# A change to a kernel

A Trainium2 kernel in raw Bass. Each change is traced through the code before it is run; then its result is given, and at the end why.

## The inputs

From the reference program:

~~~python
D_MODEL = 1024
BATCH = 1
SEQ = 256
DEPTH = 2
GRID_W = 64
CTX_LEN = 256
N_EVEN = (DEPTH + 1) // 2
N_ODD = DEPTH // 2
MIX_WIDTH = D_MODEL
DA_HEADS = 4
DA_DK = 64
DA_DV = 2 * DA_DK
MLA_HEADS = 4
MLA_NOPE = 128
MLA_ROPE = 64
MLA_V = 128
MLA_Q_LORA = 256
MLA_KV_LORA = 128
EV_IN = 3 * DA_HEADS * 2 * DA_DK + MLA_Q_LORA + MLA_KV_LORA + MLA_ROPE
NA_HEADS = 16
NA_DH = 64
NA_KH = 8
NA_KW = 16
D_FF = -(-8 * D_MODEL // (3 * 256)) * 256
ROPE_THETA = 10000.0
Q_BLOCK = 128
EPS = 1e-6
NEG_INF = -1e30
CHUNK = 64
PE_DIM = 256
M_HEADS = 4
M_DK = 256
M_DV = 256
M_QK = M_HEADS * M_DK
M_V = M_HEADS * M_DV
CONV_K = 4
R_HEADS = 4
R_DK = 256
R_DV = 512
R_QK = R_HEADS * R_DK
R_V = R_HEADS * R_DV
ROPE_BASE = 10000.0
D_FF_2 = 4 * D_MODEL
IN_SIZES = (M_QK, M_QK, M_V, M_V, M_HEADS, M_HEADS, R_QK, R_QK, R_V, R_V, D_MODEL, D_MODEL)
N_IN = M_QK * 2 + M_V * 2 + M_HEADS * 2 + R_QK * 2 + R_V * 2 + D_MODEL * 2
F_GATE_OFFSET = M_QK * 2 + M_V * 2 + M_HEADS
def setup_inputs(seed=0):
    out = dict(first_inputs(seed))
    for name, value in second_inputs(seed + 1).items():
        if name != "x":
            out[name + "_2"] = value
    return out
def setup_inputs(seed=0):
    import zlib
    import numpy as np
    out = dict(_drawn_inputs(seed))
    spreads = {}
    factors = {'da_q_g': 5.784,
     'da_k_g': 5.042,
     'da_lq1': 200.0,
     'da_lk1': 3.212,
     'da_lq2': 3.305,
     'mla_q_a_g': 8.0,
     'mla_kv_a_g': 5.48,
     'mla_q_g': 8.0,
     'mla_k_g': 8.0,
     'mla_kr_g': 8.0,
     'na_q_g': 8.0,
     'na_k_g': 8.0,
     'na_rpb': 5.832,
     'conv_b_2': 8.0,
     'm_norm_g_2': 3.234,
     'r_norm_g_2': 3.182,
     'b_ff2_2': 3.392,
     'norm3_g_2': 21.02,
     'b_ff1_2': 3.148}
    for name, (base, spread) in spreads.items():
        noise = np.random.default_rng([zlib.crc32(name.encode()), seed]).standard_normal(out[name].shape)
        drawn = base * np.exp(spread * noise) if base else spread * noise
        out[name] = __import__('jax').numpy.asarray(drawn.astype(out[name].dtype))
    for name, factor in factors.items():
        out[name] = (out[name] * factor).astype(out[name].dtype)
    return out
~~~

## The kernel

This version passes the check below. Parts that the changes do not touch are left out, as marked.

~~~python
import itertools
from contextlib import ExitStack
import numpy as np
import concourse.bass as bass
from concourse import mybir
ALU = mybir.AluOpType
ACT = mybir.ActivationFunctionType
F32 = mybir.dt.float32
F32R = mybir.dt.float32r
AX_X = mybir.AxisListType.X
P = 128
D = 1024
KD = D // P
SEQ = 256
TX = SEQ // P
GRID_W = 64
DA_H, DA_DK, DA_DV = 4, 64, 128
# ... lines 18 to 30 left out
KC = 4
CHUNK = KC * NC_
FF_PARTS = ((4, 4, 3), (11,))
MOD_PARTS = (((0, 1, 2, 3), (4, 5, 6, 7, 10, 11), (8, 9)), (tuple(range(12)),))
MOD_PACKS = [(0, (0, 1, 2, 3)), (0, (4, 5, 6, 7)), (0, (10, 11)), (0, (8, 9)),
# ... lines 36 to 58 left out
def tables():
# ... lines 60 to 66 left out
    half = DA_DK // 2
# ... lines 68 to 70 left out
    by_tile = ang.reshape(TX, P, 2, half // 2).transpose(1, 0, 2, 3)
# ... lines 72 to 86 left out
class Event:
    def __init__(self, sem, name, plan):
        self.sem, self.name, self.plan, self.count = sem, name, plan, 0
    def now(self, *step, by=1):
        self.count += by
        self.plan[(self.name, step)] = self.count
        return self.sem, by
    def after(self, *step):
        return self.sem, self.plan.get((self.name, step), 1)
    def alias(self, *step):
        self.plan[(self.name, step)] = self.count
# ... lines 98 to 103 left out
        for _ in range(2 if m < 3 else 1):
# ... lines 105 to 115 left out
def attention_units(v):
# ... lines 117 to 136 left out
    for pair in range(NA_H // 2):
        for t in range(TX):
            q = slice(t * P, (t + 1) * P)
            rows = [slice(64 * i, 64 * i + 64) for i in range(2)]
            heads = [slice((2 * pair + i) * NA_DH, (2 * pair + i + 1) * NA_DH) for i in range(2)]
# ... lines 142 to 146 left out
def build_program(nc, plan, ins, out):
    x_d, ctx_d, chunks_d, cols_d, rows_d, tabs_d, modb_d, rel_d, brows_d, bgate_d, wgate_d, nrows_d, pT_d = ins
    ctx = ExitStack()
    with ctx:
# ... lines 151 to 159 left out
        base = nc.sbuf_base - 4 * arena_floats
        cursor = [0]
        def place(name, n, dt=F32, at=None):
            start = cursor[0] if at is None else at
            if at is None:
                cursor[0] += -(-n // 8) * 8
            assert cursor[0] <= arena_floats, name
            return nc.alloc_sbuf_tensor_at(name, [P, n], dt, offset=base + 4 * start), start
        raw_, raw_at = place("raw", RING * CHUNK)
        wlo_, _ = place("w_lo", RING * CHUNK, F32R, raw_at)
# ... lines 170 to 175 stand in the diff
        X = X_[:, :].rearrange("p (w k t) -> p w k t", w=2, k=KD)
        xn_, xn_at = place("xn", 4 * D)
        xnr_, _ = place("xn_r", 4 * D, F32R, xn_at)
        G, g_at = place("G", 4096)
        G_r, _ = place("G_r", 4096, F32R, g_at)
        SCR, scr_at = place("SCR", 2048)
        SCR_r, _ = place("SCR_r", 2048, F32R, scr_at)
        colt = place("colt", ncols)[0]
        rowt = place("rowt", nrows)[0]
        gt = rowt[0:4, 0:1280].rearrange("p (a t) -> p a t", a=5)
        tabt = place("tabt", ntabs)[0]
        wgate = place("wgate", 128)[0]
        wgh = place("wgate_hi", 128, F32R)[0]
        wgl = place("wgate_lo", 128, F32R)[0]
        pT = place("pT", 512)[0]
        bias_ = place("bias_ring", 2 * NC_)[0]
# ... lines 192 to 194 left out
        stat = place("stat", 216)[0]
        small = place("small", 64)[0]
        bgate = place("bgate", 4)[0][0:4, :].rearrange("p (l g) -> p l g", l=2)
        n_big = 12288
        BIG, big_at = place("BIG", n_big)
        BIGR, _ = place("BIGR", n_big, F32R, big_at)
# ... lines 201 to 203 left out
        PS = ctx.enter_context(nc.psum_tensor("PS", [P, 8, 512], F32))
# ... lines 205 to 222 left out
        bigr = lambda a, n: BIGR[:, a:a + n]
# ... lines 224 to 245 left out
        probsT = {"da": SCR[:, 0:1024], "mla": SCR[:, 1024:2048], "na": X_[:, 2048:4096]}
# ... lines 247 to 250 left out
        v["nqT"] = pair_of((bigr(10240, 2048), SCR_r), 256, 8)
        v["nkT"] = pair_of((xhi_, G_r), 512, 8)
# ... lines 253 to 260 left out
        rqkT = big(4096, 4096).rearrange("p (c t) -> p c t", c=16)
        rv = big(8192, 4096).rearrange("p (t c) -> p t c", t=2)
        mv = free_a[:, 2048:4096].rearrange("p (t c) -> p t c", t=2)
        mo = free_b[:, 2048:4096].rearrange("p (t c) -> p t c", t=2)
        gm, gr = X_[:, 2048:4096].rearrange("p (t d) -> p t d", t=2), xn[:, 2:4, :]
        hm = [xn[:, t, :] for t in range(2)]
        hr = [free_a[:, 2048:4096], free_b[:, 2048:4096]]
        ymT = pair_of((bigr(4096, 2048), bigr(6144, 2048)), 256, 8)
# ... lines 269 to 274 stand in the diff
        pe_gate = SCR[:, 0:1024].rearrange("p (b s t) -> p b s t", b=2, s=2)
        cols_in = ev("cols_in")
        ident_in = ev("ident_in")
        tab_in, x_in, rel_in, wgate_in = ev("tab_in"), ev("x_in"), [ev("rel_in0"), ev("rel_in1")], ev("wgate_in")
        modb_in, nrows_in, pT_in = ev("modb_in"), ev("nrows_in"), ev("pT_in")
        w_in = [ev(f"w_in{i}") for i in range(RING)]
        bias_in = [ev(f"bias_in{i}") for i in range(2)]
        hi_ready, lo_ready = ev("hi_ready"), ev("lo_ready")
# ... lines 283 to 285 left out
        projected = ev("projected")
        stored = ev("stored")
# ... lines 288 to 291 left out
        copied_v, copied_s = ev("copied_v"), ev("copied_s")
# ... lines 293 to 295 left out
        scaled, full_ready, mods_ready = ev("scaled"), ev("full_ready"), ev("mods_ready")
# ... lines 297 to 304 left out
        unit_acted, qk_ready, qk_ready_act = ev("unit_acted"), ev("qk_ready"), ev("qk_ready_act")
# ... lines 306 to 310 left out
        hidden = ev("hidden")
        def gate(l, kind, k, who):
            return modc[l][:, kind * 8 + k, who:who + 1]
        def copy_plan():
            plan_ = {}
            def add(key, nb, tiles, dst, width=P, kind="plain"):
# ... lines 317 to 360 left out
        def _(pe):
            reader = {}
            state = {"c": 0, "b": 0, "m": 0, "unturned": None}
            split = []
            def claim(*banks):
                for b in banks:
                    if b in reader:
                        pe.wait_ge(*reader.pop(b))
# ... lines 369 to 374 left out
            def take_chunk(st, l, k_tiles=KC):
                c = state["c"]
                state["c"] += 1
                plan.setdefault(("first chunk", st, l), c)
                hi_slot = len(split) % HI_RING
                split.append(c)
                pe.wait_ge(*lo_ready.after(c))
                return c, tuple(a.rearrange("p (k n) -> p k n", k=k_tiles) for a in (w_hi[:, hi_slot, :], w_lo[:, c % RING, :]))
            def used(c):
                projected.alias("used", c)
            def ends(mm, c, st, l, j, g=0):
                mm.then_inc(*projected.now(st, l, j, g))
# ... lines 387 to 394 left out
            def project_tok(st, l, n, k_tiles, lhs, groups=1, freed=stored, n0=0, biased=False, need=None, between=None,
                            width=NC_, tiles_of=None, side=None, deep=None):
                deep = deep or range(-(-k_tiles // KC))
                for j in range(n0, n0 + n):
# ... lines 399 to 401 left out
                    for kg in deep:
                        if need and j == n0:
                            pe.wait_ge(*need(kg))
                        c, w = take_chunk(st, l)
                        by_tile = tiles_of and j == n0 and kg == 0
                        if by_tile:
                            claim(*(b for g in range(groups) for b in (2 * (g % 2), 2 * (g % 2) + 1)))
                            for kt in range(KC):
                                pe.wait_ge(*copied_v.after(tiles_of, kt))
                                for b in range(2 * groups):
                                    mm = product(PS[:, b, 0:width], lhs(kt, b), [a[:, kt, 0:width] for a in w], kt == 0, False)
                            mm.then_inc(*projected.now(("chunk", c)))
                        elif tiles_of and j == n0:
                            pe.wait_ge(*copied_v.after(tiles_of, KD - 1))
                        for g in range(0 if by_tile else groups):
# ... lines 417 to 426 left out
                            elif g == groups - 1:
                                mm.then_inc(*projected.now(("chunk", c)))
# ... lines 429 to 431 left out
            def project_feat(st, l, n, rhs, freed, width=256, k_tiles=KD, n0=0, need=None, between=None, tiles_of=None,
# ... lines 433 to 436 left out
                for j, kg in steps:
                    if need and j == n0:
                        pe.wait_ge(*need(kg))
                    c, w = take_chunk(st, l)
                    last = kg == (k_tiles - 1) // KC
                    by_tile = tiles_of and j == n0 and kg == 0
                    if by_tile:
                        claim(*(banks_of(width, j, i)[0] for i in range(4 // per)))
                        for kt in range(KC):
                            pe.wait_ge(*copied_v.after(tiles_of, kt))
                            for s in range(4):
                                bank, at = banks_of(width, j, s // per)[0], s % per * width
                                mm = product(PS[:, bank, at:at + width], [a[:, kt, s * P:(s + 1) * P] for a in w],
                                             [a[:, kt, :] for a in rhs], kt == 0 and at == 0, False, True)
                    elif tiles_of and j == n0:
                        pe.wait_ge(*copied_v.after(tiles_of, KD - 1))
                    for s in range(0 if by_tile else 4):
                        bank, at = banks_of(width, j if side is None else side, s // per)[0], s % per * width
                        if kg == 0 and at == 0:
                            claim(bank)
                        for kt in range(KC * kg, min(KC * kg + KC, k_tiles)):
                            mm = product(PS[:, bank, at:at + width], [a[:, kt - KC * kg, s * P:(s + 1) * P] for a in w],
                                         [a[:, kt, :] for a in rhs], kt == 0 and at == 0, kt == k_tiles - 1, True)
                        if last and at + width == 512:
                            mm.then_inc(*projected.now(st, l, j, s // per))
                            reader[bank] = freed(j, s // per)
                    if last:
                        plan[("last chunk", st, l, j)] = c
                    else:
                        mm.then_inc(*projected.now(("chunk", c)))
# ... lines 467 to 472 stand in the diff
                return lambda j, i: scaled.after(st, l, j)
            def sum_of_squares(key, tiles, columns=False):
                acc, n, b = sums[tiles][0], tiles * P, 7
                pe.wait_ge(*x_summed.after(key, KD - 1))
                claim(b)
                mm = pe.matmul(PS[:, b, 0:n], tab("ones"), acc, start=True, stop=True)
                if columns:
                    for t in range(2):
# ... lines 481 to 483 left out
                reader[b] = std_ready.after(key)
            def root_of_squares(key, tiles, bank=7):
                acc, n = sums[tiles][0], tiles * P
                pe.wait_ge(*x_summed.after(key, KD - 1))
                claim(bank)
                for t in range(tiles):
                    mm = pe.matmul(PS[:, bank, t:t + 1], acc[:, t * P:(t + 1) * P], tab("ones")[:, 0:1], start=True, stop=True)
                mm.then_inc(*sums_bc.now(key))
                pe.wait_ge(*rstd_diag.after(key))
                pe.matmul(PS[:, bank, 0:n], tab("ones"), sums[tiles][2][0], start=True, stop=True).then_inc(*rstd_bc.now(key))
                reader[bank] = scaled.after(key, KD - 1)
# ... lines 495 to 500 left out
            def at_steps(hooks):
                count = itertools.count()
# ... lines 503 to 507 left out
            def turn(key, nb, tiles, src, ready=None, b0=0):
                kind = copies[key][4]
                for b in range(b0, b0 + nb):
                    bank = turn_bank(key, b)
# ... lines 512 to 523 left out
            def turn_halves(key, nb, src):
                for b in range(nb):
                    bank = turn_bank(key, b)
# ... lines 527 to 533 left out
            def await_copies(key, nb):
                pe.wait_ge(*copied_v.after(key, (nb - 1) // 2 * 2))
                if nb > 1:
                    pe.wait_ge(*copied_s.after(key, nb // 2 * 2 - 1))
            def copied(key, n=KD):
                return lambda kg: copied_v.after(key, min(KC * kg + KC, n) - 1)
            def attend(at_start, at_step):
# ... lines 541 to 552 left out
                def turn_probs(ph, u):
                    _, b, _, slot = attention_banks(ph, u)
# ... lines 555 to 639 left out
            def mod_chunk():
# ... lines 641 to 647 left out
                i, last = MOD_PACKS[n][1].index(j), len(MOD_PACKS[n][1]) - 1
# ... lines 649 to 658 left out
                if i == last and kg == 1:
                    mm.then_inc(*projected.now("mod", n))
                    reader[b] = mod_rows.after(n)
                    state["unturned"] = n
                else:
                    mm.then_inc(*projected.now(("chunk", c)))
# ... lines 665 to 685 left out
            def even_mixer():
# ... lines 687 to 700 left out
                pe.wait_ge(*copied_v.after("mlac", 2))
                pe.wait_ge(*copied_s.after("mlac", 2))
# ... lines 703 to 714 left out
                pe.wait_ge(*copied_s.after("daq", 3))
                pe.wait_ge(*copied_s.after("dak", 3))
                def turn_latent():
# ... lines 718 to 720 left out
                    turn_halves("qr", 2, lambda b, t, half: heads[:, t, 2 * b + half, 128:192])
# ... lines 722 to 733 left out
                    if i in (29, 30, 31):
                        turn_y(2 * (i - 29), 2)
                attend(turn_latent, at_step)
                turn_y(6, 2)
            def swiglu(l, tiles):
                width = tiles * P
                between = None if l else mod_row
# ... lines 741 to 746 stand in the diff
                    last = part == len(FF_PARTS[l]) - 1
                    if l == 0 and last:
                        mod_end(1, 0)
                    project_feat("ffn_out", l, 2, ffT[l], n0=2 * part, k_tiles=2 * n, width=width,
                                 freed=updated("ffn_out", l), between=between if l or not last else None,
                                 need=lambda kg: hidden.after("ffn", l, 2 * n0 + min(KC * kg + KC, 2 * n) - 1))
                    n0 += n
                    tiles_of = None
            pe.wait_ge(*cond_ready.after())
            pe.wait_ge(*ident_in.after())
            for _ in range(4):
                mod_chunk()
            root_of_squares(("mix", 0), 4, 0)
            for _ in range(4):
# ... lines 761 to 763 left out
            project_feat("w_out", 0, 2, y4T, width=512, freed=updated("w_out", 0), need=copied("y0"), between=mod_row)
            mod_end(0, 2)
            root_of_squares(("ffn", 0), 4)
            swiglu(0, 4)
            root_of_squares(("mix", 1), 4)
            project_tok("od_q", 1, 2, KD, tokens(hT[4]), 1, tiles_of=("mix", 1))
# ... lines 770 to 773 left out
            pe.wait_ge(*copied_v.after("naq", 7))
            pe.wait_ge(*copied_v.after("nak", 7))
# ... lines 776 to 810 left out
            for l in range(2):
                lhs = tokens(hT[2])
                for j in range(4):
# ... lines 814 to 819 left out
                    if j == 0:
# ... lines 821 to 828 left out
                        mm.then_inc(*projected.now("gates", l, 0, 0))
# ... lines 830 to 875 left out
                need, between = copied(("n2", l)), after_two(("n2", l))
                for part in range(2):
                    project_feat("ff1", l, 4, hT[2], freed=evicted("ff1", l), n0=4 * part, need=need, between=between,
                                 crossed=part == 0)
                    need = between = None
                    for nb in range(2):
                        for kg in range(4):
                            if nb == 0:
                                pe.wait_ge(*hidden.after("ff1", l, 4 * part + kg, 0))
                            c, w = take_chunk("ff2", l)
                            for s in range(4):
                                bank, at = 4 + 2 * nb + s // 2, s % 2 * 256
# ... lines 888 to 893 left out
                                if part == 1 and kg == 3 and at:
                                    mm.then_inc(*projected.now("ff2", l, nb, s // 2))
# ... lines 896 to 898 left out
                            else:
                                mm.then_inc(*projected.now(("chunk", c)))
# ... lines 901 to 903 left out
                for b in range(4):
# ... lines 905 to 910 left out
                    mm.then_inc(*projected.now("w_pe", l, 0, b))
# ... lines 912 to 915 left out
                project_feat("pe_g", l, 2, hT_b, need=copied(("n3", l)),
                             freed=lambda j, i: scaled.after("pe_g", l, 2 * j + i))
# ... lines 918 to 920 left out
        def _(sp):
# ... lines 922 to 927 left out
            for c in range(1, n_chunks):
                if c == 2:
                    sp.dma_start(X[:, 0, :, :], x_d).then_inc(*x_in.now(by=16))
                    sp.dma_start(X[:, 1, :, :], ctx_d).then_inc(*x_in.now(by=16))
# ... lines 932 to 936 left out
                if c >= RING:
                    sp.wait_ge(*projected.after("used", c - RING))
                if c == first("w_out", 1) + AHEAD:
                    for part in range(2):
                        if part == 0:
                            sp.wait_ge(*projected.after("od_kv", 1, 3, 1))
# ... lines 943 to 951 left out
                for l in range(2):
                    if c == first("mqk", l) + RING:
                        sp.wait_ge(*(x_ready.after("ffn_out", 1, 1, 1) if l == 0 else x_ready.after("pe_g", 0, 1, 1)))
# ... lines 955 to 958 left out
                if ("bias", c - 2) in plan:
                    b = plan[("bias", c - 2)]
                    if b == 0:
                        sp.wait_ge(*x_ready.after("ffn_out", 1, 1, 1))
                    if b >= 2:
                        sp.wait_ge(*stored.after("bias", b - 2))
# ... lines 965 to 970 left out
            sp.wait_ge(out_done.sem, out_done.count)
        @block.scalar
        def _(act):
            def link(ins, e=act_chain, *key):
                ins.then_inc(*e.now(*key))
                act.wait_ge(e.sem, e.count)
# ... lines 977 to 979 left out
            def split_to(last):
                while state["split"] < min(last + 1, len(chunks)):
# ... lines 982 to 985 left out
                    if i >= HI_RING:
                        act.wait_ge(*projected.after("used", chunks[i - HI_RING]))
                    act.activation(w_hi[:, i % HI_RING, :], ring[:, n % RING, :], ACT.Copy).then_inc(*hi_ready.now(n))
# ... lines 989 to 994 left out
            def copy_turned(key, b0=0, nb=None):
                blocks, tiles, width, dst, kind = copies[key]
                for b in range(b0, b0 + (nb or blocks)):
                    src = PS[:, turn_bank(key, b), 0:tiles * P]
                    if kind in ("plain", "one"):
                        if b % 2 or kind == "one":
                            act.wait_ge(*turned.after(key, b))
                            act.activation(dst(b), src, ACT.Copy).then_inc(*copied_s.now(key, b))
                    elif kind == "parts":
                        act.wait_ge(*turned.after(key, b))
                        act.activation(dst(b)[0], src, ACT.Copy).then_inc(*copied_s.now(key, b))
            def square(key, tiles, k):
                acc, _, sq = sums[tiles]
# ... lines 1008 to 1012 left out
            def tail(key, k, write=True):
                if write:
                    act.activation(hT_of(key)[0][:, k, :], X[:, 0, k, :], ACT.Copy,
                                   scale=gain_of(key, k)).then_inc(*copied_s.now(key, k))
# ... lines 1017 to 1031 left out
            def root_mod(key, tiles):
                bank = 0 if key == ("mix", 0) else 7
# ... lines 1034 to 1037 left out
            def norm_mod(key, tiles, part, middle=None):
                l, kind = key[1], 0 if key[0] == "mix" else 3
                act.wait_ge(*mods_ready.after(l, part))
                def high(k):
                    act.wait_ge(*full_ready.after(key, k))
                    act.activation(hT[tiles][0][:, k, :], full[tiles][:, k, :], ACT.Copy).then_inc(*copied_s.now(key, k))
                for k in range(KD):
                    act.wait_ge(*scaled.after(key, k))
# ... lines 1046 to 1059 left out
            def attend(at_start, at_step):
                probT = {ph: probsT[ph].rearrange("p (b k) -> p b k", b=2) for ph in ("da", "mla")}
                def exps(ph, u):
                    d = units[ph][u]
                    s, _, _, slot = attention_banks(ph, u)
                    top, total, _ = stat_cols(ph, u)
# ... lines 1066 to 1071 left out
                def copy_probs(ph, u):
                    nk = units[ph][u]["nk"]
                    act.wait_ge(*probs_turned.after(ph, u))
                    act.activation(probT[ph][:, u % 2, 0:nk], PS[:, attention_banks(ph, u)[1], 0:nk],
                                   ACT.Copy).then_inc(*probsT_ready.now(ph, u))
# ... lines 1077 to 1085 left out
            def attend_pairs():
                us = units["na"]
                probT = probsT["na"].rearrange("p (b i k) -> p b i k", b=2, i=2)
                def exps(u):
# ... lines 1090 to 1098 left out
                    exp_ready.alias("na", u)
                def copy_probs(u):
                    for i, b in enumerate(pair_banks(u)[1]):
                        act.wait_ge(*probs_turned.after("na", u, i))
                        act.activation(probT[:, u % 2, i, :], PS[:, b, :], ACT.Copy).then_inc(*probsT_ready.now("na", u, i))
# ... lines 1104 to 1109 left out
            def modulation(n):
                act.wait_ge(*projected.after("mod", n))
                if n >= 4:
                    act.wait_ge(*mod_turned.after(n - 4))
                act.activation(mod_rows_of(n), PS[:, 5 + n % MOD_BANKS, :], ACT.Copy).then_inc(*mod_rows.now(n))
            def swiglu(l, tiles):
                for j in range(11):
                    if l:
                        split_for("ffn_in", l, j)
                    else:
# ... lines 1120 to 1125 stand in the diff
                        act.activation(SCR[:, n % 2 * 512:n % 2 * 512 + 512], PS[:, banks_of(tiles * P, j, i)[0], :],
                                       ACT.Silu).then_inc(*unit_acted.now("ffn_in", l, j, i))
                    if l == 0 and j + 1 in (4, 8):
                        for n in range(2):
                            ffn_step(first + 4 + 2 * (j + 1 + n) + 4 * (j + 1 == 8))
            def ffn_step(at):
                split_to(at + 1)
                n = (at - first - 4) // 2
# ... lines 1134 to 1138 left out
            act.activation(cond[:, :, 2 * (PACK - 1):2 * PACK], col("cond").rearrange("p (k c) -> p k c", c=2),
                           ACT.Silu).then_inc(*cond_ready.now())
# ... lines 1141 to 1143 left out
            first_ev = place_of[plan["first chunk", "ev_in", 0]]
# ... lines 1145 to 1155 left out
            def square_part(key, j, z, g):
                act.wait_ge(*stored.after("ev_in", 0, j, g))
# ... lines 1158 to 1168 left out
            for t in range(4):
                act.wait_ge(*projected.after("uq", 0, t, 0))
                act.activation(q_l0[:, t, :].rearrange("p (s n) -> p s n", s=2), PS[:, 2 * (t % 2):2 * (t % 2) + 2, 0:384],
                               ACT.Copy).then_inc(*stored_s.now("uq", 0, t, 0))
# ... lines 1173 to 1179 left out
            for t in range(4):
                act.wait_ge(*projected.after("ukv", 0, t, 0))
# ... lines 1182 to 1223 left out
            for k in range(KD):
                if k % 4 == 0:
                    split_for("ffn_out", 0, 4 + k // 4)
                act.wait_ge(*x_ready.after("ffn_out", 0, 4 + k // 4, k % 4))
# ... lines 1228 to 1248 left out
            def in_place(st, l, n, buf, func, n0=0):
                for j in range(n0, n0 + n):
                    split_for(st, l, j)
                    act.wait_ge(*stored.after(st, l, j, 0))
                    act.activation(buf[:, :, j * 512:(j + 1) * 512], buf[:, :, j * 512:(j + 1) * 512],
                                   func).then_inc(*tok_acted.now(st, l, j, 0))
            for l in range(2):
                split_for("mqk", l, 0)
                deviation(("n1", l), 2, True)
                def silu(j):
                    act.wait_ge(*qk_ready.after("mqk", l, j, 0))
                    act.activation(mqkT[:, 4 * j:4 * j + 4, :], mqkT[:, 4 * j:4 * j + 4, :],
                                   ACT.Silu).then_inc(*qk_ready_act.now("m", l, j))
                for j in range(4):
# ... lines 1263 to 1265 left out
                    act.wait_ge(*scaled.after("mqk", l, j))
# ... lines 1267 to 1288 left out
                act.activation(small[:, 24:32], PS[:, 5, 0:8], ACT.Copy).then_inc(*gate_cols.now(l))
                in_place("mo", l, 1, mo, ACT.Sigmoid, 1)
                rope_in = SCR[:, 0:1024].rearrange("p (s t) -> p s t", s=4)
                for j in range(4):
                    split_to(place_of[plan["last chunk", "rqk", l, j]] + AHEAD + (j < 3))
                    act.wait_ge(*scaled.after("rqk", l, j))
# ... lines 1295 to 1297 left out
                    ins.then_inc(*unit_acted.now("rqk", l, j, 0))
# ... lines 1299 to 1371 left out
        def _(dve):
            def link(ins, e=vec_chain, *key):
                ins.then_inc(*e.now(*key))
                dve.wait_ge(e.sem, e.count)
# ... lines 1376 to 1389 left out
            def copy_turned(key, b0=0, nb=None):
                blocks, tiles, width, dst, kind = copies[key]
                for b in range(b0, b0 + (nb or blocks)):
# ... lines 1393 to 1398 left out
                    dve.wait_ge(*copied_s.after(key, b))
                    hi, lo = dst(b)
                    dve.tensor_tensor(lo, src, hi.bitcast(F32), ALU.subtract).then_inc(*copied_v.now(key, b))
            def split(pair, src):
                link(dve.tensor_copy(pair[0], src))
                return dve.tensor_tensor(pair[1], src, pair[0].bitcast(F32), ALU.subtract)
            def add_square(key, tiles, k):
                acc, _, sq = sums[tiles]
# ... lines 1407 to 1409 left out
                if k:
                    dve.tensor_tensor(acc, acc, sq[k % 2], ALU.add).then_inc(*x_summed.now(key, k))
# ... lines 1412 to 1417 left out
            def norm_mod(key, tiles, lead=2, mod=None, at_tile=None, ahead=None):
                whos, n = tiles // 2, tiles * P
                bank = 0 if key == ("mix", 0) else 7
# ... lines 1421 to 1428 left out
                def scale(k):
                    o = full[tiles][:, k, :].rearrange("p (w t) -> p w t", w=whos)
                    dve.tensor_tensor(o, X[:, 0:whos, k, :], r, ALU.mult).then_inc(*scaled.now(key, k))
                def low(k):
                    dve.wait_ge(*copied_s.after(key, k))
                    hi, lo = (a[:, k, :] for a in hT[tiles])
                    dve.tensor_tensor(lo, full[tiles][:, k, :], hi.bitcast(F32), ALU.subtract).then_inc(*copied_v.now(key, k))
# ... lines 1436 to 1447 left out
            def finish(key, ks, write=True):
                for k in ks:
                    if write:
                        dve.wait_ge(*copied_s.after(key, k))
                        hi, lo = (a[:, k, :] for a in hT_of(key))
                        dve.scalar_tensor_tensor(lo, X[:, 0, k, :], gain_of(key, k), hi.bitcast(F32), ALU.mult,
                                                 ALU.subtract).then_inc(*copied_v.now(key, k))
# ... lines 1455 to 1459 left out
            def rms_sums(key, x4, sq, by_act=False):
                _, t, g, d = x4.shape
# ... lines 1462 to 1469 left out
            def rms_scale(key, x4, gains):
                _, t, g, d = x4.shape
# ... lines 1472 to 1497 left out
            def attend(at_start, at_step):
# ... lines 1499 to 1505 left out
                def norms(ph, u):
                    if ph == "mla":
                        return
                    _, o, r = stat_cols(ph, u)
# ... lines 1510 to 1517 left out
                def outs(ph, u):
                    d, b = units[ph][u], attention_banks(ph, u)[2]
                    _, o, r = stat_cols(ph, u)
# ... lines 1521 to 1537 left out
            def attend_pairs():
# ... lines 1539 to 1557 left out
                def outs(u):
                    pair, q = us[u]["out"]
                    dve.wait_ge(*attended.after("na", u))
                    split([a[:, pair, q] for a in yT_na], PS[:, pair_banks(u)[2], 0:P]).then_inc(*y_out.now("na", u))
# ... lines 1562 to 1575 left out
            def modulation(l, part):
# ... lines 1577 to 1579 left out
                dve.wait_ge(*mod_turned.after(max(n for n, (layer, _) in enumerate(MOD_PACKS)
                                                  if layer == l and n <= (0, 2, 3)[part] + 6 * l)))
                runs = [j for j in js if j - 1 not in js]
                for j0 in runs:
# ... lines 1584 to 1586 left out
                    ins = dve.tensor_tensor(m, PS[:, 4, 8 * j0:8 * (j0 + n)].rearrange("p (k c) -> p k c", c=2), bias, ALU.add)
                    link(ins, *((mod_stored, l, part) if j0 == runs[-1] else (vec_chain,)))
                for kind, name in ((1, "mix_g"), (4, "ffn_g")):
                    if 2 * kind + 1 not in js:
                        continue
                    m = modc[l][:, kind * 8:kind * 8 + 8, :]
                    g = col(name)[:, l * 8:l * 8 + 8].unsqueeze(2).to_broadcast([P, 8, 2])
                    link(dve.scalar_tensor_tensor(m, m, 1.0, g, ALU.add, ALU.mult))
                link(dve.memset(small[:, 17:18], 0.0), mods_ready, l, part)
            def residual(st, l, kind, j0=0, key=None, before_bank=None):
                tiles = 2 if l else 4
                whos = tiles // 2
                if x_ready.count:
                    dve.wait_ge(x_ready.sem, x_ready.count)
                before = []
                for j in range(2):
                    for i in range(2 if l else 4):
                        bank, slabs = banks_of(tiles * P, j, i)
                        if before_bank:
                            before_bank(j, i)
                        elif i == 0:
# ... lines 1608 to 1614 stand in the diff
                                                               X[:, w, k, :], ALU.mult, ALU.add)
                        ins.then_inc(*x_ready.now(st, l, j0 + j, i))
                        for k in before:
                            finish_mod(key, tiles, k)
                        before = ks if key else []
                    for k in before:
                        finish_mod(key, tiles, k)
                    before = []
# ... lines 1623 to 1627 left out
            def store(st, l, n, groups, dst, n0=0):
                for j in range(n0, n0 + n):
                    if st != "ev_in":
                        lo_for(st, l, j)
                    for g in range(groups):
                        pair = (j * groups + g) % 2
                        o = dst(j, g)
                        dve.wait_ge(*projected.after(st, l, j, g))
                        dve.tensor_copy(o, pair_view(pair)[:, :, 0:o.shape[2]]).then_inc(*stored.now(st, l, j, g))
            def swiglu(l, tiles, key):
                width = tiles * P
                n0 = 0
                at = 0 if l else place_of[plan["first chunk", "ffn_in", 0]]
                for part, n in enumerate(FF_PARTS[l]):
                    for j in range(n0, n0 + n):
                        if l:
                            lo_for("ffn_in", l, j)
                        else:
                            lo_to(at + 2)
                            at += 2
                        for i in range(1 if l else 2):
                            u = i + (1 if l else 2)
# ... lines 1650 to 1655 stand in the diff
                                 stored, "ffn_in", l, j, u)
                            k = ks[0] - 2 * n0
                            split([a[:, k:k + len(ks), :] for a in ffT[l]],
                                  s.rearrange("p (s t) -> p s t", s=len(ks))).then_inc(*hidden.now("ffn", l, ks[0]))
                            hidden.alias("ffn", l, ks[-1])
                    n0 += n
                    if l == 0 and part == 2:
                        modulation(1, 0)
                    if part == len(FF_PARTS[l]) - 1:
                        residual("ffn_out", l, 5, 2 * part, key)
                    else:
                        residual("ffn_out", l, 5, 2 * part, None,
# ... lines 1668 to 1676 left out
            ev = place_of[plan["first chunk", "ev_in", 0]]
# ... lines 1678 to 1681 left out
            split((wgh[:, :], wgl[:, :]), wgate[:, :]).then_inc(*wgate_ready.now())
# ... lines 1683 to 1694 left out
            dve.wait_ge(stored.sem, stored.count)
# ... lines 1696 to 1776 left out
            dve.wait_ge(stored.sem, stored.count)
# ... lines 1778 to 1780 left out
            dve.wait_ge(stored.sem, stored.count)
# ... lines 1782 to 1795 left out
            def biased(st, l, n, dst, n0=0, side=None):
                for j in range(n0, n0 + n):
# ... lines 1798 to 1800 left out
                    dve.wait_ge(*projected.after(st, l, j, 0))
# ... lines 1802 to 1806 left out
                    ins.then_inc(*stored.now(st, l, j, 0))
# ... lines 1808 to 1849 left out
            def merge_m(l, j):
                dve.wait_ge(*projected.after("w_bm", l, j, 0))
# ... lines 1852 to 1854 left out
                dve.tensor_tensor(merged[:, :, cols], pair_view(j), gm[:, :, cols],
                                  ALU.mult).then_inc(*stored.now("w_bm", l, j, 0))
# ... lines 1857 to 2088 left out
    kg, nb = -(-k // (KC * P)), -(-n // NC_)
# ... lines 2090 to 2104 left out
def lay_out(i):
# ... lines 2106 to 2116 left out
    for l in range(2):
# ... lines 2118 to 2128 left out
        n0 = 0
# ... lines 2130 to 2148 left out
        for half in (slice(0, 2048), slice(2048, 4096)):
# ... lines 2150 to 2179 left out
    plan = {}
    for _ in range(2):
        nc = bacc.Bacc("TRN2", target_bir_lowering=False, num_devices=1, dynamic_dma_scratch_size=2048)
        ins = [nc.dram_tensor(n + "_in", a.shape, F32, kind="ExternalInput").ap() for n, a in zip(NAMES, arrays)]
# ... lines 2184 to 2187 left out
~~~

## The check

Each version is built for the chip and then run in the instruction-level simulator with its race detector on. The run must end, and the outputs must be finite and agree with the reference within bounds. A version can fail by a data race, a semaphore race, a deadlock, NaN or inf, wrong values, a read of memory that it has not written, or a refusal by the build. The simulator fills memory that was never written with NaN and refuses most reads of bytes that still belong to an earlier tile. The race detector takes semaphore waits and drains, with what follows from them, as order. Queue order serves between TensorE's matmuls and transposes, except in the row-tile case below; on another engine it does not order a compute instruction's write after an earlier compute instruction's read, whatever the distance. It also counts as data races, when nothing orders them, two engines on one PSUM bank and 32-partition quadrant, reads included; two matmuls from different row tiles of one tiling mode into one bank and quadrant; and two Pool instructions in which different Q7 cores both read or both write the same 16 partitions, the cores being counted from each operand's start partition. A wait on an engine's compute instruction covers its earlier compute instructions. Most reads of SBUF or PSUM bytes last written under another tensor's name are refused, padding included.

## Change 1, to the kernel above

~~~diff
--- before.py
+++ after.py
@@ -170,6 +170,7 @@
         whi_, _ = place("w_hi", HI_RING * CHUNK, F32R)
         xhi_, xhi_at = place("x_hi", 4096, F32R)
         xlo_, xlo_at = place("x_lo", 4096, F32R)
+        xboth_, _ = place("x_both", 8192, F32R, xhi_at)
         free_a, _ = place("free_a", 4096, F32, xhi_at)
         free_b, _ = place("free_b", 4096, F32, xlo_at)
         X_ = place("X", 4 * D)[0]
@@ -269,6 +270,8 @@
         yrT = pair_of((bigr(0, 4096), bigr(8192, 4096)), 256, 16)
         merged = SCR[:, :].rearrange("p (t c) -> p t c", t=2)
         ffT = {l: pair_of((bigr(0, k * n), bigr(k * n, k * n)), n, k) for l, n, k in ((0, 512, 8), (1, 256, 22))}
+        x_both = xboth_[:, :].rearrange("p (h k t) -> p h k t", h=2, t=256)[:, :, 0:KD, :]
+        ff_both = bigr(0, 44 * 256).rearrange("p (h k t) -> p h k t", h=2, t=256)
         ff2T = pair_of((bigr(0, 4096), bigr(4096, 4096)), 256, 16)
         pT2 = (bigr(8192, 512), bigr(8704, 512))
         pw = big(9216, 2048).rearrange("p (k t) -> p k t", k=KD)
@@ -467,6 +470,35 @@
                     used(c)
                     if between:
                         between(kg)
+            def project_wide(st, n, both, freed, k_tiles=KD, n0=0, need=None, tiles_of=None):
+                for j in range(n0, n0 + n):
+                    for kg in range(-(-k_tiles // KC)):
+                        if need and j == n0:
+                            pe.wait_ge(*need(kg))
+                        c, (hi, lo) = take_chunk(st, 1)
+                        last = kg == (k_tiles - 1) // KC
+                        kts = range(KC * kg, min(KC * kg + KC, k_tiles))
+                        by_tile = tiles_of and j == n0
+                        order = [(kt, s) for kt in kts for s in range(4)] if by_tile else [(kt, s) for s in range(4) for kt in kts]
+                        for kt, s in order:
+                            bank = 4 * (j % 2) + s
+                            if kt == 0:
+                                claim(bank)
+                            if by_tile and s == 0:
+                                pe.wait_ge(*copied_v.after(tiles_of, kt))
+                            w = slice(s * P, (s + 1) * P)
+                            pe.matmul(PS[:, bank, 0:256], lo[:, kt - KC * kg, w], both[:, 0, kt, :], start=kt == 0, stop=False,
+                                      skip_group_check=True)
+                            mm = pe.matmul(PS[:, bank, :].rearrange("p (h t) -> p h t", h=2), hi[:, kt - KC * kg, w], both[:, :, kt, :],
+                                           start=False, stop=kt == k_tiles - 1, skip_group_check=True)
+                            if kt == k_tiles - 1 and s % 2:
+                                mm.then_inc(*projected.now(st, 1, j, s // 2))
+                                reader[bank - 1] = reader[bank] = freed(j, s // 2)
+                        if last:
+                            plan[("last chunk", st, 1, j)] = c
+                        else:
+                            mm.then_inc(*projected.now(("chunk", c)))
+                        used(c)
             def updated(st, l):
                 return lambda j, i: x_ready.after(st, l, j, i)
             def evicted(st, l):
@@ -741,6 +773,11 @@
                 tiles_of = ("ffn", l)
                 first_u = 1 if l else 2
                 n0 = 0
+                if l:
+                    project_wide("ffn_in", 11, x_both, lambda j, i: stored.after("ffn_in", 1, j, i), tiles_of=tiles_of)
+                    project_wide("ffn_out", 2, ff_both, updated("ffn_out", 1), 2 * 11,
+                                 need=lambda kg: hidden.after("ffn", 1, min(KC * kg + KC, 22) - 1))
+                    return
                 for part, n in enumerate(FF_PARTS[l]):
                     project_feat("ffn_in", l, n, hT[tiles], n0=n0, tiles_of=tiles_of, between=between, width=width,
                                  freed=lambda j, i: (unit_acted if i < first_u else stored).after("ffn_in", l, j, i))
@@ -1120,6 +1157,18 @@
                         ffn_step(first + 4 + 2 * j + 4 * sum(j >= n for n in (4, 8)))
                     for i in range(1 if l else 2):
                         n = j if l else 2 * j + i
+                        if l:
+                            if n >= 2:
+                                act.wait_ge(*hidden.after("ffn", 1, 2 * n - 3))
+                            for a in range(2):
+                                o, b = SCR[:, 1024 * a + n % 2 * 512:1024 * a + n % 2 * 512 + 512], 4 * (n % 2) + 2 * a
+                                act.wait_ge(*projected.after("ffn_in", 1, j, a))
+                                act.activation(o.rearrange("p (s t) -> p s t", s=2), PS[:, b:b + 2, 256:512],
+                                               ACT.Copy).then_inc(*scaled.now("ffn_in", 1, j, a))
+                            act.wait_ge(*stored.after("ffn_in", 1, j, 0))
+                            o = SCR[:, n % 2 * 512:n % 2 * 512 + 512]
+                            act.activation(o, o, ACT.Silu).then_inc(*unit_acted.now("ffn_in", 1, j, 0))
+                            continue
                         act.wait_ge(*projected.after("ffn_in", l, j, i))
                         if n >= 2:
                             act.wait_ge(*hidden.after("ffn", l, 2 * n - 3 if l else n - 2))
@@ -1608,7 +1657,14 @@
                             lo_for(st, l, j0 + j)
                         dve.wait_ge(*projected.after(st, l, j0 + j, i))
                         ks = [4 * j + s for s in slabs]
-                        for k in ks:
+                        if l and st == "ffn_out":
+                            for half in range(2):
+                                for k in ks:
+                                    ins = dve.scalar_tensor_tensor(X[:, 0, k, :], PS[:, 4 * j + k % 4, 256 * half:256 * half + 256],
+                                                                   gate(1, kind, k, 0), X[:, 0, k, :], ALU.mult, ALU.add)
+                                if half == 0:
+                                    link(ins)
+                        for k in () if l and st == "ffn_out" else ks:
                             for w in range(whos):
                                 at = 256 * w if l == 0 else 256 * (k % 2)
                                 ins = dve.scalar_tensor_tensor(X[:, w, k, :], PS[:, bank, at:at + 256], gate(l, kind, k, w),
@@ -1650,6 +1706,21 @@
                             unit = j if l else 2 * j + i
                             ks = [2 * j, 2 * j + 1] if l else [unit]
                             s = SCR[:, unit % 2 * 512:unit % 2 * 512 + 512]
+                            if l:
+                                up = SCR[:, 1024 + unit % 2 * 512:1536 + unit % 2 * 512]
+                                for a, o in ((0, s), (1, up)):
+                                    b = 4 * (j % 2) + 2 * a
+                                    dve.wait_ge(*scaled.after("ffn_in", 1, j, a))
+                                    half = o.rearrange("p (s t) -> p s t", s=2)
+                                    ins = dve.tensor_tensor(half, half, PS[:, b:b + 2, 0:256], ALU.add)
+                                    ins.then_inc(*stored.now("ffn_in", 1, j, a))
+                                dve.wait_ge(stored.sem, stored.count)
+                                dve.wait_ge(*unit_acted.after("ffn_in", 1, j, 0))
+                                link(dve.tensor_tensor(s, s, up, ALU.mult))
+                                split([a[:, 2 * j:2 * j + 2, :] for a in ffT[1]],
+                                      s.rearrange("p (s t) -> p s t", s=2)).then_inc(*hidden.now("ffn", 1, 2 * j))
+                                hidden.alias("ffn", 1, 2 * j + 1)
+                                continue
                             dve.wait_ge(*unit_acted.after("ffn_in", l, j, i))
                             dve.wait_ge(*projected.after("ffn_in", l, j, u))
                             link(dve.tensor_tensor(s, s, PS[:, banks_of(width, j, u)[0], :], ALU.mult),
~~~

### Trace

1. Hunks in diff order.
 - H1: `x_both`, 8192 F32R columns placed at `xhi_at`, a new name over `x_hi` and `x_lo`.
 - H2: views `x_both` [P,2,8,256] and `ff_both` [P,2,22,256] over `BIGR` 0..11263.
 - H3: `project_wide`, PE, banks `4*(j%2)+s`, event `projected`, reader entries per bank.
 - H4: PE `swiglu` for l=1 calls it for `ffn_in` (11 blocks) and `ffn_out` (2 blocks), then returns.
 - H5: ACT `swiglu` for l=1 copies PSUM columns 256:512 to SCR, increments `scaled`, waits `stored`, applies Silu, increments `unit_acted`.
 - H6: DVE `residual` for l=1 `ffn_out` makes two passes over X, one per bank half.
 - H7: DVE `swiglu` for l=1 waits `scaled`, adds columns 0:256 and increments `stored`; then it waits `unit_acted`, multiplies, splits and increments `hidden`.

2. H1 space and geometry. `x_hi` and `x_lo` are 4096 floats each and are placed in turn, so `x_both` spans exactly both. `place` with `at` does not move the cursor, so no space is added. With h=2, t=256 the k extent is 16, so half 1 starts at column 4096, which is `x_lo`'s start. Geometry closes.

3. H1 naming. Who writes these bytes under `x_both`? The ACT line `act.activation(hT[tiles][0][:, k, :], full[tiles][:, k, :], ACT.Copy)` and DVE `low` write through `hT[2]`, and nothing in the diff rebinds `hT`. No instruction writes through `xboth_`; it is only the moving operand of `project_wide`. The check refuses most reads of bytes last written under another tensor's name. The definition of `hT` is in left-out lines, but it cannot use a name that this diff introduces. This is a finding, met in layer 1's FFN if the run gets there.

4. H2. `ffT[1]` is `bigr(0, 5632)` and `bigr(5632, 5632)`; `ff_both` has half stride 22*256 = 5632 in the same tensor `BIGR`. It closes by name and by index.

5. H3 PSUM bits. For j=0, kt=0, s=0: `lo` times `both[:, 0]` with start=True covers bank 0, columns 0:256. By the Trainium skill's PSUM page the flag clears the bits of the whole 2 KiB bank. The next matmul, start=False over 512 columns, adds on 0:256 and overwrites 256:512, whose bits are clear. Later kt values add to both halves. One matmul yields 512 columns, one bank. The halves hold lo·xhi + hi·xhi and hi·xlo, so their sum is the wanted three-term product.

6. H3 banks. j=0 uses 0..3, j=1 uses 4..7, j=2 uses 0..3 again. At kt=0 `claim(bank)` waits on the reader left at s=1 or s=3: `stored.after("ffn_in", 1, 0, 0)` for banks 0 and 1, a=1 for banks 2 and 3. DVE's add with its `stored` increment comes after it waited for ACT's copy out of the same pair, so both readers are covered. Bank 7 after `root_of_squares(("ffn", 1))` is claimed through `scaled.after(key, KD - 1)`. The order of banks closes if `scaled` counts correctly.

7. H5 and H7, one unit. For j=0: ACT waits `projected("ffn_in",1,0,0)`, copies banks 0,1 columns 256:512 to SCR 0:512, and increments `scaled`; the same for a=1 into SCR 1024:1536. DVE waits, adds in place, and increments `stored`. ACT waits `stored` for a=0 and runs Silu; DVE waits `unit_acted` and multiplies. For n=2, ACT first waits `hidden.after("ffn",1,1)`, an alias of unit 0's split, before reusing the SCR slot. At n=10 the wait names index 17, unit 8. The slots close. ACT and DVE touch one bank only in turn, by way of `scaled`.

8. Which engine owns `scaled`? DVE increments it in `norm_mod`: `dve.tensor_tensor(o, X[:, 0:whos, k, :], r, ALU.mult).then_inc(*scaled.now(key, k))`. H5 adds `.then_inc(*scaled.now("ffn_in", 1, j, a))` on ACT. `Event.now` does `self.count += by` and stores that one running count as the target, in the order in which the Python code emits instructions, not in run order. Are the two orders the same?

9. Count by hand. The scalar block stands before the vector block. ACT emits 11 blocks times 2, so 22 increments, and their targets are 1..22 if no left-out ACT line adds any. DVE is emitted next, so its first scale for `("mix", 0)`, k=0, records target 23 and k=7 records 30. On the machine ACT's 22 increments belong to layer 1's FFN, long after mix 0.

10. Run it. PE finishes the statistics for `("mix", 0)`; DVE performs scale(0), and `scaled` becomes 1. ACT's `norm_mod` executes `act.wait_ge(*scaled.after(key, k))` with k=0 and target 23. DVE can add at most its own scales for this key, 8 in all, before it needs ACT: `low(k)` starts with `dve.wait_ge(*copied_s.after(key, k))`, which ACT produces only after the wait. The semaphore stays at 8 or less. ACT's 22 increments lie behind the blocked wait in ACT's own stream. PE blocks too, on `copied_v.after` for this key or on the claim of bank 0 with target 30.

11. Could the emission order be the reverse and save it? If DVE were numbered first with N increments in total, ACT's would be N+1..N+22. DVE in layer 1's `swiglu` would then wait for N+1, while its later `scaled` increments (second program's `mqk`, `pe_g`) come after that wait. The count could not be reached either. Could `plan` repair it on the second build? `plan` holds only the running counts of the first build, with the same order. The suspicion stands under both orders.

12. H6. Pass half=0 updates X for both k of the pair, then `link(ins)` increments `vec_chain` and waits for it; pass half=1 reads X again. The link is on the last instruction, and a wait on it covers the earlier one. Bank `4*j + k%4` with `ks = 4*j + s` matches `4*(j%2)+s`. Each instruction has one PSUM tensor input; the other is SBUF. It closes.

13. H7 hazards. `dve.wait_ge(stored.sem, stored.count)` precedes the multiply, so `up` is complete; `unit_acted` covers Silu. `link` separates the multiply from the split. `stored` stays a DVE-only event, so its numbering holds. It closes.

14. H4. `need(kg)` for `ffn_out` names indices 3, 7, ..., 21, all set by `now` or `alias`; kg=5 covers kt 20 and 21. It closes.

15. Ranking. Two faults: the shared `scaled` event, which stalls ACT at the first modulation of layer 0, and the `x_both` read under a name never written, reachable only in layer 1. The first is met earlier and on every schedule. No operand in the printed lines looks refusable by the build. The forecast is a hang at `scaled` for `("mix", 0)`.

Verdict before the run: it deadlocks (chance of passing: 4 in 100).

### Result

The version deadlocked.

~~~text
DeadlockException: Deadlock detected!
simulate(): machine quiescent with 26 timeline(s) still parked — deadlock:
  core 0 I-136: parked on SemWait { wait: SyncWait { sync_type: semaphore, id: 142, ant_name: Some("scaled"), wait_mode: sem_ge_imm, wait_value: Some(30), wait_reg: None }, receive_overhead_ns: 12 }
  core 0 I-14486: parked on SemWait { wait: SyncWait { sync_type: semaphore, id: 124, ant_name: Some("projected"), wait_mode: sem_ge_imm, wait_value: Some(9), wait_reg: None }, receive_overhead_ns: 0 }
  core 0 I-15273: parked on SemWait { wait: SyncWait { sync_type: semaphore, id: 142, ant_name: Some("scaled"), wait_mode: sem_ge_imm, wait_value: Some(23), wait_reg: None }, receive_overhead_ns: 8 }
[cut]
~~~

## Trying a fix

Steps 8 to 10 found it: the 22 ACT targets on `scaled` shift layer 0's first and eighth scales to 23 and 30, the values parked on in I-15273 and I-136. An ACT-only event, `copied_s`, must count them. Step 3's naming slip also needs mending.

~~~diff
--- before.py
+++ after.py
@@ -273,4 +273,5 @@
         x_both = xboth_[:, :].rearrange("p (h k t) -> p h k t", h=2, t=256)[:, :, 0:KD, :]
         ff_both = bigr(0, 44 * 256).rearrange("p (h k t) -> p h k t", h=2, t=256)
+        wide_hT = {2: (x_both[:, 0, :, :], x_both[:, 1, :, :])}
         ff2T = pair_of((bigr(0, 4096), bigr(4096, 4096)), 256, 16)
         pT2 = (bigr(8192, 512), bigr(8704, 512))
@@ -1078,5 +1079,6 @@
                 def high(k):
                     act.wait_ge(*full_ready.after(key, k))
-                    act.activation(hT[tiles][0][:, k, :], full[tiles][:, k, :], ACT.Copy).then_inc(*copied_s.now(key, k))
+                    act.activation(wide_hT.get(tiles, hT[tiles])[0][:, k, :], full[tiles][:, k, :],
+                                   ACT.Copy).then_inc(*copied_s.now(key, k))
                 for k in range(KD):
                     act.wait_ge(*scaled.after(key, k))
@@ -1165,5 +1167,5 @@
                                 act.wait_ge(*projected.after("ffn_in", 1, j, a))
                                 act.activation(o.rearrange("p (s t) -> p s t", s=2), PS[:, b:b + 2, 256:512],
-                                               ACT.Copy).then_inc(*scaled.now("ffn_in", 1, j, a))
+                                               ACT.Copy).then_inc(*copied_s.now("ffn_in", 1, j, a))
                             act.wait_ge(*stored.after("ffn_in", 1, j, 0))
                             o = SCR[:, n % 2 * 512:n % 2 * 512 + 512]
@@ -1481,5 +1483,5 @@
                 def low(k):
                     dve.wait_ge(*copied_s.after(key, k))
-                    hi, lo = (a[:, k, :] for a in hT[tiles])
+                    hi, lo = (a[:, k, :] for a in wide_hT.get(tiles, hT[tiles]))
                     dve.tensor_tensor(lo, full[tiles][:, k, :], hi.bitcast(F32), ALU.subtract).then_inc(*copied_v.now(key, k))
                 for k in range(lead):
@@ -1711,5 +1713,5 @@
                                 for a, o in ((0, s), (1, up)):
                                     b = 4 * (j % 2) + 2 * a
-                                    dve.wait_ge(*scaled.after("ffn_in", 1, j, a))
+                                    dve.wait_ge(*copied_s.after("ffn_in", 1, j, a))
                                     half = o.rearrange("p (s t) -> p s t", s=2)
                                     ins = dve.tensor_tensor(half, half, PS[:, b:b + 2, 0:256], ALU.add)
~~~

`scaled` is again numbered by DVE alone, and `copied_s` by ACT in its own stream order. The two `norm_mod` writers now store layer 1's FFN operand through `x_both`, the name that `project_wide` reads. The bytes stay the same if `hT[2]` starts at `x_hi` and `x_lo`, which is likely. The chief risk is a left-out reader of `hT[2]` or a left-out assumption about bank timing; no space is added. Chance of passing: 77 in 100.

The patched version passed the check.

The pass confirms that `scaled`, numbered by DVE alone, no longer stalls the run, and the version was not run on a chip. The patch cures that fault and adds no order: `copied_s` carries the same handover, and the wide product stays. The `wide_hT` hunks were not tested alone, so the naming slip they mend is not proven; they rest on the left-out definition of `hT`, as the forecast says with "likely". Other writers through `hT[2]` keep their old name.

## Why change 1 failed

The rule comes from the code: `Event.now` numbers targets in emission order, so a wait on a recorded target is right when every increment that the target counts can complete before the wait, and every increment emitted later is ordered after the wait or after the counted ones. Emission order that matches completion order is enough for this, but the order among the counted increments is free. Before the change the printed `scaled` increments were all DVE's, in one stream, which kept the two orders the same. A chip would hang too (not run): the debugging page of the Trainium skill lists unsatisfiable semaphore waits as a cause of hangs.

The trace in hindsight. Steps 8 to 10 decided it, and the run bears out their count. It also settles step 9's condition that no left-out ACT line adds to `scaled` before DVE's first. Step 11's reverse order was hypothetical and remains untested. The second suspected fault, in step 3, was not reached by the first run; it rested on the left-out definition of `hT`. The patched version writes and reads that operand through `x_both`, so its pass does not show whether the old naming would have been refused.

To carry over. When an added increment reuses an event whose targets come from a running count at emission, check whether compute instructions of one engine make all its increments. If not, recount the targets of the block emitted next, and check for each wait that the increments its target counts can complete before it and that no uncounted increment can take their place.
